# A change to a kernel

A Trainium2 kernel in Tile for eight cores. Each change is traced through the code before it is run; then its result is given, and at the end why.

## The inputs

From the reference program:

~~~python
D_MODEL = 2048
BATCH = 1
SEQ = 256
DEPTH = 2
MIX_WIDTH = D_MODEL
HEAD_DIM = 128
Q_BLOCK = 128
SB_WIDTH = MIX_WIDTH // 2
SB_HEADS = SB_WIDTH // HEAD_DIM
SC_WIDTH = MIX_WIDTH - SB_WIDTH
SC_GROUPS = SC_WIDTH // HEAD_DIM
CONV_WIDTH = 3
CHUNK = 128
SG_WIDTH = MIX_WIDTH // 2
SG_GROUP_DIM = 128
SG_GROUPS = SG_WIDTH // SG_GROUP_DIM
FOX_WIDTH = MIX_WIDTH - SG_WIDTH
FOX_HEADS = FOX_WIDTH // HEAD_DIM
IN_AB = 3 * SB_WIDTH + 3 * SC_WIDTH
IN_CD = 2 * SG_WIDTH + 3 * FOX_WIDTH + FOX_HEADS
D_FF = 5632
EPS = 1e-6
kernel_name = "hybrid_stickbreak_shortconv_chunkgmlp_fox_block"
_drawn_inputs = setup_float32
def setup_float32(seed: int = 0) -> dict:
    key = jax.random.key(0)
    ks = iter(jax.random.split(key, 32))
    f32 = jnp.float32
    def w(shape, fan_in):
        return jax.random.normal(next(ks), shape, f32) * (fan_in ** -0.5)
    def gain(n):
        return 1.0 + 0.02 * jax.random.normal(next(ks), (n,), f32)
    inp = {}
    inp["x"] = jax.random.normal(next(ks), (BATCH, SEQ, D_MODEL), f32)
    inp["l0_mix_norm_g"] = gain(D_MODEL)
    inp["l0_w_in"] = w((D_MODEL, IN_AB), D_MODEL)
    inp["l0_sc_conv_w"] = w((CONV_WIDTH, SC_WIDTH), CONV_WIDTH)
    inp["l0_w_out"] = w((MIX_WIDTH, D_MODEL), MIX_WIDTH)
    inp["l0_ffn_norm_g"] = gain(D_MODEL)
    inp["l0_ffn_up"] = w((D_MODEL, 2 * D_FF), D_MODEL)
    inp["l0_ffn_conv_w"] = w((CONV_WIDTH, 2 * D_FF), CONV_WIDTH)
    inp["l0_ffn_down"] = w((D_FF, D_MODEL), D_FF)
    inp["l1_mix_norm_g"] = gain(D_MODEL)
    inp["l1_w_in"] = w((D_MODEL, IN_CD), D_MODEL)
    inp["l1_fox_b_f"] = 1.0 + 0.5 * jax.random.normal(next(ks), (FOX_HEADS,), f32)
    inp["l1_sg_w"] = w((SG_GROUPS, CHUNK, CHUNK), CHUNK)
    inp["l1_sg_b"] = 1.0 + 0.1 * jax.random.normal(next(ks), (SG_GROUPS, CHUNK), f32)
    inp["l1_sg_norm_g"] = gain(SG_WIDTH)
    inp["l1_w_out"] = w((MIX_WIDTH, D_MODEL), MIX_WIDTH)
    inp["l1_ffn_norm_g"] = gain(D_MODEL)
    inp["l1_ffn_up"] = w((D_MODEL, 2 * D_FF), D_MODEL)
    inp["l1_ffn_conv_w"] = w((CONV_WIDTH, 2 * D_FF), CONV_WIDTH)
    inp["l1_ffn_down"] = w((D_FF, D_MODEL), D_FF)
    inp["final_norm_g"] = gain(D_MODEL)
    return inp
def setup_float32(seed=0):
    import zlib
    import numpy as np
    out = dict(_drawn_inputs(seed))
    spreads = {}
    factors = {'l0_ffn_norm_g': 4.036,
     'l1_mix_norm_g': 4.796,
     'l1_sg_norm_g': 72.167,
     'l1_ffn_norm_g': 23.494,
     'final_norm_g': 23.655,
     'l1_sg_b': 2.948,
     'l1_fox_b_f': 2.993}
    for name, (base, spread) in spreads.items():
        noise = np.random.default_rng([zlib.crc32(name.encode()), seed]).standard_normal(out[name].shape)
        drawn = base * np.exp(spread * noise) if base else spread * noise
        out[name] = __import__('jax').numpy.asarray(drawn.astype(out[name].dtype))
    for name, factor in factors.items():
        out[name] = (out[name] * factor).astype(out[name].dtype)
    return out
def setup_inputs():
    return {k: jnp.asarray(v).astype(jnp.bfloat16) for k, v in setup_float32(0).items()}
~~~

## The kernel

This version passes the check below. Parts that the changes do not touch are left out, as marked.

~~~python
from collections import deque
import concourse.bass as bass
from concourse import mybir
BF = mybir.dt.bfloat16
F32 = mybir.dt.float32
FR = mybir.dt.float32r
ALU = mybir.AluOpType
ACTF = mybir.ActivationFunctionType
AX = mybir.AxisListType
RG = [list(range(8))]
CORES = ("core_a", "core_b", "hbm")
P = 128
D = 2048
EPS = 1e-6
SCALE = 128 ** -0.5
NEG = -1e30
TAB_LOG = "natural_log_exp_and_others"
TAB_EXP = "exp_and_others"
GELU_A = 0.7978845608028654
# ... lines 20 to 25 stand in the diff
    def get(self):
        if self.val is None:
            self.val = self.make()
        return self.val
    def __getitem__(self, idx):
        return View(lambda: self.get()[idx], self.base, self.key + (str(idx),))
    def __getattr__(self, name):
        if name.startswith("_"):
            raise AttributeError(name)
        return lambda *a, **k: View(lambda: getattr(self.get(), name)(*a, **k), self.base, self.key + (name, str(a), str(k)))
class Pool:
    def __init__(self, pool):
        self.pool = pool
    def tile(self, *a, **k):
        return View(lambda: self.pool.tile(*a, **k))
def real(v):
    return v.get() if isinstance(v, View) else v
# ... lines 43 to 48 stand in the diff
        return self.ins
class Program:
    def __init__(self):
        self.steps = []
        self.last = None
    def add(self, eng, fn, a, k, after=(), group=None):
        if group is not None and self.last == group:
            self.steps[-1].calls.append((fn, a, k))
            return self.steps[-1]
        st = Step(eng, [(fn, a, k)], after)
# ... lines 59 to 65 stand in the diff
        for part in ORDER.split():
            first, _, n = part.partition("+")
            at += int(first)
            for _ in range(int(n or 0) + 1):
                res.append(at)
                at += 1
        return res
class Engine:
    def __init__(self, prog, eng, name):
        self.prog, self.eng, self.name = prog, eng, name
    def __getattr__(self, op):
        if op.startswith("_"):
            raise AttributeError(op)
        fn = getattr(self.eng, op)
        return lambda *a, after=(), **k: self.prog.add(self.name, fn, a, k, after)
# ... lines 81 to 95 left out
def kernel(tc, ins, outs):
    nc = tc.nc
    from contextlib import ExitStack
    with ExitStack() as es:
        _body(tc, nc, ins, outs, es)
def _body(tc, nc, ins, outs, es):
# ... lines 102 to 104 left out
    ap_ = es.enter_context(tc.sbuf_pool(name="ap", bufs=1))
    tp = es.enter_context(tc.sbuf_pool(name="tp", bufs=2))
# ... lines 107 to 110 left out
    nc.scalar.dma_start(out=prm0[:], in_=ins["l0_mix_norm_g"].rearrange("(k p) -> k p", p=P))
    xt = wp.tile([P, 2, D], BF, name="xt", tag="wd")
    nc.sync.dma_start(out=xt[:, 0, 0:1024], in_=x[0, 0:P, 0:1024])
    pid = nc.sync.partition_id()
    vpid = nc.vector.partition_id()
    quad = pid % 4
    side = pid // 4
    nc.scalar.preload_act_table_set(TAB_LOG)
# ... lines 119 to 124 stand in the diff
        return prog.add("P", nc.tensor.transpose, (out, in_, ident), {}, group=(id(out.base), "TR"))
    def bank(dt=F32):
        return pp.tile([P, 512 if dt == F32 else 1024], dt, name="bank", tag="bank")
    queue = deque()
    hist = []
    SYNC = mybir.DependencyInfo(mybir.DependencyClass.Sync, mybir.DependencyReason.DATA)
    def pump(n, gate=None):
        for i in range(min(n, len(queue))):
            out, in_ = queue.popleft()[1]
            after = hist[-3:-2] + ([gate] if gate is not None and i == 0 else [])
            hist.append(S.dma_start(out=out, in_=in_, after=after))
            trickle(1)
    def wload(out, in_, key):
        queue.append((key, (out, in_)))
    def need(key):
        while any(k == key for k, _ in queue):
# ... lines 141 to 143 left out
    xown = ap_.tile([P, 2, 256], BF, name="xown")
# ... lines 145 to 151 left out
    def small_dma(out, in_):
        with nc.allow_non_contiguous_dma(reason="small parameters"):
# ... lines 154 to 156 left out
    def trickle(n):
        for _ in range(min(n, len(small))):
            out, in_ = small.popleft()
            prog.add("S", small_dma, (out, in_), {})
# ... lines 161 to 177 left out
    S.dma_start(out=xt[:, 0, 1024:D], in_=x[0, 0:P, 1024:D])
    win0 = []
    for b in range(3):
        t = wp.tile([P, 16, 256], BF, name=f"win0{b}", tag=f"win{b}")
        for kh in range(2):
            src = ins["l0_w_in"][kh * 1024:(kh + 1) * 1024, bass.ds(side * 3072 + quad * 256 + b * 1024, 256)]
            S.dma_start(out=t[:, 8 * kh:8 * kh + 8, :], in_=src.rearrange("(k p) n -> p k n", p=P))
# ... lines 185 to 187 left out
        if b == 0:
            S.dma_start(out=xt[:, 1, :], in_=x[0, P:2 * P, :])
    def load_in1():
        tiles = [wp.tile([P, 16, 256], BF, name=f"win1{j}", tag=f"win{j}") for j in range(3)]
        res = {}
        for j, b in enumerate((1, 2, 3, 4, 0)):
            dst = tiles[j // 2][:, :, (j % 2) * P:(j % 2 + 1) * P]
            src = ins["l1_w_in"][:, bass.ds(pid * P + b * 1024, P)]
            for kh in range(2):
                wload(dst[:, 8 * kh:8 * kh + 8, :],
                      src[1024 * kh:1024 * (kh + 1), :].rearrange("(k p) n -> p k n", p=P), ("in", 1))
            res[b] = dst
# ... lines 200 to 206 left out
    def load_up(l):
        res = {}
        w = ins[f"l{l}_ffn_up"]
        for name, off, base, n in (("g1", 0, 0, 384), ("u1", 5632, 0, 384), ("g2", 0, 384, 320), ("u2", 5632, 384, 320)):
            t = wp.tile([P, 16, n], BF, name=f"up{l}{name}", tag=f"up{name}")
            for k in range(4):
                src = w[512 * k:512 * (k + 1), bass.ds(pid * 704 + off + base, n)]
                wload(t[:, 4 * k:4 * k + 4, :], src.rearrange("(k p) n -> p k n", p=P), (name, l))
# ... lines 215 to 223 left out
        for i in range(2):
            wload(t5[64 * i:64 * i + 64, :], w[640:704, 1024 * i:1024 * (i + 1)], ("down", l))
        return t, t5
    def cmask(name, init, fill, op, cm, pat, dt=F32):
        t = const.tile([P, P], dt, name=name)
        G.memset(t[:], init)
        G.affine_select(out=t[:], in_=t[:], compare_op=op, fill=fill, base=0,
                        pattern=[[pat, P]], channel_multiplier=cm)
# ... lines 232 to 238 stand in the diff
    epsc = const.tile([P, 1], F32, name="epsc")
    V.memset(epsc[:], D * EPS / 8)
    mhalf = const.tile([P, 1], F32, name="mhalf")
    V.memset(mhalf[:], -0.5)
    nones = const.tile([P, P], FR, name="nones")
    V.memset(nones[:].bitcast(F32), -1.0)
    ones1 = const.tile([P, 1], BF, name="ones1")
    V.memset(ones1[:], 1.0)
# ... lines 247 to 250 left out
    sel = const.tile([P, 2], F32, name="sel")
    V.tensor_copy(out=sel[:].unsqueeze(2), in_=sel8[:, :, bass.ds(vpid, 1)])
# ... lines 253 to 263 left out
    def send(dst, src, i, **k):
        cc = link["cc"]
        inc = cc.remote_dma_broadcast_einops(dst, src, remote_sem=cc.sems[i], **k)
        cc.wait_inc(cc.sems[i], inc, acquire=[dst])
    prog.add("X", open_link, [t[:] for t in recv_mix + recv_x + recv_y + recv_ss + recv_sf + recv_st], {})
    sems = iter(range(34))
    def gather(dst, src):
        return prog.add("X", send, (dst, src, next(sems)), dict(repeat="R p f -> S p R f"))
    def alltoall(dst, src):
        return prog.add("X", send, (dst, src, next(sems)), dict(rearrange="R p S f -> S p R f"))
    negk = cmask("negk", 0.0, NEG, ALU.is_gt, -1, 1, BF)
    tinc = rounded("tinc", cmask("tincb", -1.0, 0.0, ALU.is_ge, 1, -1, BF))
    xres = ap_.tile([P, 2, 256], F32, name="xres")
    def rstd_col(ss_ap):
        rc = tp.tile([P, 2], FR, name="rc")
        G.tensor_tensor(out=rc[:, 0:1], in0=ss_ap, in1=mhalf[:], op=ALU.pow)
        return rc
    def rstd_row(rc):
# ... lines 282 to 288 stand in the diff
        V.tensor_reduce(out=s[:], in_=ssg[:].rearrange("p r o -> p o r"), axis=AX.X, op=ALU.add)
        return s
    ssi = iter(recv_ss)
    prmT = const.tile([P, 32], F32, name="prmT")
    gown = {("ffn", 0): 19, ("mix", 1): 21, ("ffn", 1): 23}
    xg = [ap_.tile([P, 2, P], F32, name=f"xg{h}") for h in range(2)]
# ... lines 295 to 302 stand in the diff
        for s in range(2):
            d = V.scalar_tensor_tensor(out=pay[:, s, :], in0=delta[s], scalar=prmT[:, gi + s:gi + s + 1],
                                       in1=xg[h][:, s, :], op0=ALU.mult, op1=ALU.add)
            gather(recv_x[h][:, s], pay[:, s, :])
# ... lines 307 to 313 stand in the diff
            for s in range(2):
                mm(b[:, 0:1], lhsT=sq[:, s, :], rhs=ones1[:], start=(s == 0), stop=(s == 1), skip_group_check=True)
            if key[0] == "mix":
                for s in range(2):
                    mm(b[:, 8:16], lhsT=pay[:, s, :], rhs=wf[:, s, :], start=False, stop=(s == 1), skip_group_check=True)
                ssp = tp.tile([P, 8, 2], F32, name="ssf")
                A.activation(out=ssp[:, :, 0], in_=b[:, 0:1].to_broadcast([P, 8]), func=ACTF.Identity, bias=epsc[:])
                e = A.copy(out=ssp[:, :, 1], in_=b[:, 8:16])
                alltoall(dst[:], ssp[:])
            else:
                ssp = tp.tile([P, 2], F32, name="ssp")
                e = A.activation(out=ssp[:], in_=b[:, 0:1].to_broadcast([P, 2]), func=ACTF.Identity, bias=epsc[:])
                gather(dst[:], ssp[:])
            return e
        return dst, rest, d
    flat_x = recv_x[0][:].rearrange("p s r f -> p (s r f)").rearrange("p (r f) -> p r f", r=8)
    b = bank()
    for i in range(26):
        mm(b[:, 0:P], lhsT=identb[:], rhs=identb[:], start=True, stop=True)
    ut = ap_.tile([P, 11, 258], F32, name="ut")
    g0 = const.tile([P, 16], F32, name="g0")
    b = bank(BF)
    TR(b[:, 0:16], prm0[:], identb[0:16, 0:16])
    V.tensor_scalar(out=g0[:], in0=b[:, 0:16], scalar1=D ** 0.5, scalar2=None, op0=ALU.mult)
    hT, rst0, rcs = [], [None] * 2, []
    def xpose(h):
        t = wp.tile([P, 16, P], BF, name=f"hT{h}", tag=f"hT{h}")
        for c in range(2):
            b = bank(BF)
            for j in range(8):
                kb = c * 8 + j
                TR(b[:, j * P:(j + 1) * P], xt[:, h, kb * P:(kb + 1) * P], identb[:])
            V.tensor_tensor(out=t[:, c * 8:c * 8 + 8, :], in0=b[:].rearrange("p (k t) -> p k t", k=8),
                            in1=g0[:, c * 8:c * 8 + 8].unsqueeze(2).to_broadcast([P, 8, P]), op=ALU.mult)
        hT.append(t)
        junk = ut[:].rearrange("p a b -> p (a b)")[:, 0:D]
        ss = tp.tile([P, 1], F32, name="ss0")
        A.activation(out=junk, in_=xt[:, h, :], func=ACTF.Square, accum_out=ss[:])
        V.tensor_scalar(out=ss[:], in0=ss[:], scalar1=D * EPS, scalar2=None, op0=ALU.add)
        rcs.append(rstd_col(ss[:]))
    pqk = [bank(), bank()]
    pv = [bank(), bank()]
    def in0(h, blk, cb, kbs=range(16)):
        dst = pqk[h][:, (2 * blk + cb) * P:(2 * blk + cb + 1) * P] if blk < 2 else pv[h][:, cb * P:(cb + 1) * P]
        for kb in kbs:
# ... lines 359 to 367 stand in the diff
    def qk_evac(h):
        rb = rst0[h]
        q0t[h] = tp.tile([P, 2, P], BF, name="q")
        V.scalar_tensor_tensor(out=q0t[h][:], in0=v3(pqk[h][:, 0:256]), scalar=SCALE, in1=bc2(rb), op0=ALU.mult, op1=ALU.mult)
        k0t[h] = ap_.tile([P, 2, P], BF, name=f"k0{h}")
        V.tensor_tensor(out=k0t[h][:], in0=v3(pqk[h][:, 256:512]), in1=bc2(rb), op=ALU.mult)
    def v_evac(h):
        vTt[h] = tp.tile([P, 2, P], BF, name="vT")
        V.tensor_tensor(out=vTt[h][:], in0=v3(pv[h][:, 0:256]), in1=bc2(rst0[h]), op=ALU.mult)
    def v_tok(h):
        b = bank(BF)
# ... lines 379 to 385 stand in the diff
        first = True
        for hd in range(2):
            for kb in range(nb):
                sl = z[:, (hd * nb + kb) * P:(hd * nb + kb + 1) * P]
                mm(sl, lhsT=k0t[kb][:, hd, :], rhs=q0t[h][:, hd, :], start=first, stop=False, skip_group_check=True)
                first = False
            mm(sl, lhsT=identb[:], rhs=negk[:], start=False, stop=True, skip_group_check=True)
        n = 256 * nb
        az = ap_.tile([P, 512], F32, name="az")
        A.activation(out=az[:, 0:n], in_=z[:, 0:n], func=ACTF.Abs)
        A.activation(out=az[:, 0:n], in_=az[:, 0:n], func=ACTF.Exp, scale=-1.0)
        A.activation(out=az[:, 0:n], in_=az[:, 0:n], func=ACTF.Ln, bias=1.0)
        return az
    sp0 = [None] * 2
    def att_sp(h, az):
        n = 256 * (h + 1)
        sp = sp0[h] = ap_.tile([P, 512], FR, name="sp")
        V.scalar_tensor_tensor(out=sp[:, 0:n], in0=z0[h][:, 0:n], scalar=0.0, in1=az[:, 0:n], op0=ALU.max, op1=ALU.add)
    def att_cum(h):
        z, az = z0[h], sp0[h]
        nb = h + 1
        n = 256 * nb
        mm(z[:, 0:n], lhsT=tinc[:], rhs=az[:, 0:n], start=False, stop=True, skip_group_check=True)
        if h:
            for hd in range(2):
                mm(z[:, 2 * hd * P:(2 * hd + 1) * P], lhsT=nones[:], rhs=az[:, (2 * hd + 1) * P:(2 * hd + 2) * P],
# ... lines 412 to 452 stand in the diff
        b = bank(BF)
        TR(b[:, 0:32], prm[:], identb[0:32, 0:32])
        V.tensor_copy(out=prmT[:], in_=b[:, 0:32])
        V.tensor_scalar(out=prmT[:, 19:25], in0=b[:, 19:25], scalar1=D ** 0.5, scalar2=None, op0=ALU.mult)
        b = bank(BF)
        for h in range(2):
            for s in range(2):
                TR(b[:, (s * 2 + h) * P:(s * 2 + h + 1) * P], xown[:, h, s * P:(s + 1) * P], identb[:])
        V.tensor_copy(out=xres[:], in_=b[:, 0:512].rearrange("p (s t) -> p s t", s=2))
    cwh = const.tile([P, 66], F32, name="cwh")
    V.memset(cwh[:], 1.0)
    for l in range(2):
        V.memset(cwh[:, 30 * l + 15:30 * l + 30], 0.5)
    V.memset(cwh[64:P, 60:66], 0.5)
    cwT = const.tile([P, 66], F32, name="cwT")
# ... lines 468 to 474 stand in the diff
    wo0 = load_out(0)
    up0 = load_up(0)
    wdn0 = load_down(0)
    pump(6)
    def in0_pair(h, blk):
        for kh in range(2):
            for cb in range(2):
                in0(h, blk, cb, range(8 * kh, 8 * kh + 8))
    xpose(0)
    in0_pair(0, 0)
    rst0[0] = rstd_row(rcs[0])
    xpose(1)
    in0_pair(0, 1)
    qk_evac(0)
    in0(1, 0, 0)
    az0 = att_z(0)
    rst0[1] = rstd_row(rcs[1])
    conv_pre(0)
# ... lines 493 to 498 stand in the diff
    v_evac(0)
    conv_in(0)
# ... lines 501 to 508 stand in the diff
    in0(1, 2, 0)
    az1 = att_z(1)
    conv_pre(1)
    in0(1, 2, 1)
    v_evac(1)
    conv_in(1)
    convw()
    cw0, cw1 = 0, 1
# ... lines 517 to 519 left out
    def outproj(h, wo, kmap):
        res = []
        for cb in range(2):
            b = bank()
            for kb in range(16):
                R, s = kmap(kb)
                mm(b[:, 0:P], lhsT=wo[:, kb, cb * P:(cb + 1) * P], rhs=recv_mix[h][:, R, s * P:(s + 1) * P],
                   start=(kb == 0), stop=(kb == 15))
            res.append(b[:, 0:P])
        return res
    km0 = lambda kb: (kb // 2, kb % 2)
    km1 = lambda kb: (kb % 8, kb // 8)
    acts = []
    for h in range(2):
        t = ap_.tile([P, 6, P], BF, name=f"act{h}")
        acts.append(t)
# ... lines 536 to 539 left out
    def up_start(h, bk, w, cw):
        blocks = list(range(4 * bk, min(4 * bk + 4, 11)))
        return [h, bk, bank(), blocks, cw], w
    def up_part(op, js, hooks={}):
        (h, bk, b, blocks, cw), w = op
        def lhs(i, kb):
            if i == 10:
                return w["t"][:, kb, :]
            n = "gu"[i % 2]
            j = i // 2
            if j < 3:
                return w[n + "1"][:, kb, j * P:(j + 1) * P]
            return w[n + "2"][:, kb, (j - 3) * P:(j - 2) * P]
        for j in js:
            for kb in KB:
                mm(b[:, j * P:(j + 1) * P], lhsT=lhs(blocks[j], kb), rhs=recv_x[h][:, kb % 2, kb // 2, :],
                   start=(kb == 0), stop=(kb == 15), skip_group_check=True)
            if j in hooks:
                hooks[j]()
    def up_mm(h, bk, w, cw, hooks={}):
        op = up_start(h, bk, w, cw)
# ... lines 561 to 563 left out
    def up_ev0(st):
        h, bk, b, blocks, cw = st
        T = h * P
        nb = len(blocks)
        V.tensor_tensor(out=ut[:, 4 * bk:4 * bk + nb, 2 + T:2 + T + P],
                        in0=b[:, 0:nb * P].rearrange("p (j t) -> p j t", j=nb),
                        in1=rbs[h][:].unsqueeze(1).to_broadcast([P, nb, P]), op=ALU.mult)
    def up_tap0(st):
        h, bk, b, blocks, cw = st
# ... lines 573 to 579 stand in the diff
        for j, i in enumerate(blocks):
            V.scalar_tensor_tensor(out=c[:, j, :], in0=ut[:, i, T + k:T + k + P],
                                   scalar=tap(cw, i, k), in1=c[:, j, :],
                                   op0=ALU.mult, op1=ALU.add)
    def up_gate(st):
# ... lines 585 to 591 stand in the diff
            cv = c[:].rearrange("p (a b) t -> p a b t", b=2)
            gate(sg[:], cv[:, :, 0, :], cv[:, :, 1, :], acts[h][:, 2 * bk:2 * bk + 2, :])
# ... lines 594 to 607 stand in the diff
        up_taps(st, 2)
        up_gate(st)
    def up_ev(st):
        up_ev0(st)
        up_tap0(st)
        flush()
# ... lines 614 to 621 stand in the diff
            mm(b[:, j * P:(j + 1) * P], group=(id(b0.base), id(b1.base), j), lhsT=t5[64 * i:64 * i + 64, col:col + P],
               rhs=acts[h][64 * i:64 * i + 64, 5, :], start=False, stop=True, skip_group_check=True)
    def down(h, wd, units, bs):
        e = None
        for bk, k0, k1 in units:
            if bk not in bs:
                bs[bk] = bank()
            b = bs[bk]
            for j in range(4):
                nb = 4 * bk + j
                for kk in range(k0, min(k1, 5)):
                    mm(b[:, j * P:(j + 1) * P], lhsT=wd[0][:, kk, nb * P:(nb + 1) * P], rhs=acts[h][:, kk, :],
                       start=(kk == 0 and j == 0), stop=False, skip_group_check=True)
            if k1 == 6 and bk >= 2:
                for j in range(4):
                    pair(h, wd[1], (4 * (bk - 2) + j) * P, bs[bk - 2], b, j)
# ... lines 638 to 644 stand in the diff
        for s in range(2):
            b = bank()
            for r in range(8):
                mm(b[:, 0:P], lhsT=identb[:], rhs=recv_y[h][:, r, s * P:(s + 1) * P], start=(r == 0), stop=(r == 7))
            res.append(b[:, 0:P])
        return res
    G.memset(ut[:, :, 0:2], 0.0)
    negq = cmask("negq", 0.0, NEG, ALU.is_ge, 1, -1, BF)
    tgt = rounded("tgt", cmask("tgtb", 1.0, 0.0, ALU.is_gt, 1, -1, BF))
    tle = rounded("tle", cmask("tleb", -1.0, 0.0, ALU.is_ge, -1, 1, BF))
# ... lines 655 to 658 left out
    sgg = prmT[:, 27:28]
    m1 = [dict(), dict()]
    def wst():
        b = bank(BF)
        TR(b[:, 0:P], sgw[:], identb[:])
        V.tensor_tensor(out=wsT[:], in0=b[:, 0:P], in1=wmask[:], op=ALU.mult)
    def in1(h, ssg, ups):
        d = m1[h]
        bv, bu, b3 = bank(), bank(), bank()
        xk = lambda kb: recv_x[h][:, kb % 2, kb // 2, :]
        def tokmajor(dst, blk, start=True):
            for kb in KB:
                mm(dst, lhsT=xk(kb), rhs=win1[blk][:, kb, :], start=(start and kb == 0), stop=(kb == 15), skip_group_check=True)
        def featmajor(dst, blk, start=True):
            for kb in KB:
# ... lines 674 to 680 stand in the diff
        featmajor(b3[:, 0:P], 2)
        tot = ss_total(ssg)
        rc = rstd_col(tot[:, 0:1])
        up_ev0(ups)
        featmajor(b3[:, P:256], 3)
        rb = rstd_row(rc)
        rc = rc[:, 0:1].bitcast(F32)
        tokmajor(b3[:, 256:384], 4)
# ... lines 689 to 701 stand in the diff
        A.activation(out=fa[:], in_=fa[:], func=ACTF.Exp, scale=-1.0)
        A.activation(out=fa[:], in_=fa[:], func=ACTF.Ln, bias=1.0)
        up_tap0(ups)
        q = tp.tile([P, P], BF, name="q1")
        V.scalar_tensor_tensor(out=q[:], in0=b3[:, 0:P], scalar=SCALE, in1=rb[:], op0=ALU.mult, op1=ALU.mult)
        k = ap_.tile([P, P], BF, name=f"k1{h}")
        V.tensor_tensor(out=k[:], in0=b3[:, P:256], in1=rb[:], op=ALU.mult)
# ... lines 709 to 715 stand in the diff
            mm(lg[:, kb * P:(kb + 1) * P], lhsT=q[:], rhs=k1[kb][:], start=(kb == 0), stop=False, skip_group_check=True)
        mm(lg[:, h * P:(h + 1) * P], lhsT=identb[:], rhs=negq[:], start=False, stop=False, skip_group_check=True)
        featmajor(bu[:, 0:P], 0)
        for kb in range(h + 1):
            mm(lg[:, kb * P:(kb + 1) * P], lhsT=lf1[kb][:, 0:1].to_broadcast([P, P]), rhs=(tgt if kb == 0 else tle)[:],
               start=False, stop=True, skip_group_check=True)
        n = (h + 1) * P
        up_taps(ups, 1)
        nmx = tp.tile([P, 1], F32, name="nmx")
# ... lines 725 to 742 stand in the diff
        G.tensor_tensor(out=var[:], in0=var[:], in1=mhalf[:], op=ALU.pow)
        gu = ap_.tile([P, P], F32, name=f"gu{h}")
        gelu2(us[:], u2[:], u2[:], gu[:])
        d["vn"] = vn = tp.tile([P, P], BF, name="vn")
        V.tensor_scalar(out=vn[:], in0=gv[:], scalar1=mu[:], scalar2=var[:], op0=ALU.subtract, op1=ALU.mult)
        d.update(pb=pb_, gu=gu)
    def mix1_a(h):
        d = m1[h]
        n = (h + 1) * P
        tb = bank(BF)
# ... lines 753 to 759 stand in the diff
        for kb in range(h + 1):
# ... lines 761 to 767 stand in the diff
        gather(recv_mix[h][:], pay[:].rearrange("p s t -> p (s t)"))
        return e
    gB = ap_.tile([P, 256], F32, name="gB")
    V.tensor_scalar(out=gB[:], in0=gfin[:], scalar1=D ** 0.5, scalar2=None, op0=ALU.mult)
    hi, lo = [None, None], [None, None]
    ssl = [ap_.tile([P, 4], F32, name=f"ssl{h}") for h in range(2)]
    for h in range(2):
        V.memset(ssl[h][:], 0.0)
        V.memset(ssl[h][:, 2:3], D * EPS / 8)
# ... lines 777 to 787 stand in the diff
        tot = tp.tile([P, 1], F32, name="fsum")
        V.tensor_reduce(out=tot[:], in_=ssg[:].rearrange("p r o -> p (r o)"), axis=AX.X, op=ALU.add)
# ... lines 790 to 803 stand in the diff
    def y_send(h, key):
        ssx[h], rest[h], pay_done[h] = send_x(h, key, ysum(h))
    def units(k0, k1):
        return [(bk, k0, k1) for bk in range(4)]
# ... lines 808 to 816 stand in the diff
    win1.update(load_in1())
    wo1 = load_out(1)
    need(("u1", 0))
    a0 = up_start(0, 0, up0, cw0)
    up_part(a0, (0, 2, 1, 3))
    prep(0, ssx[0])
    up_ev0(a0[0])
    up_tap0(a0[0])
    out_send(1, wo0, km0, ("ffn", 0))
    need(("u2", 0))
# ... lines 827 to 885 left out
    need(("u2", 1))
# ... lines 887 to 896 left out
    split(0)
# ... lines 898 to 908 left out
    b = bank()
    for s in range(2):
        stream(b[:, s * P:(s + 1) * P], 0, s, lambda r: recv_y[0][:, r, s * P:(s + 1) * P], s == 0)
    pay = tp.tile([P, 256], BF, name="fpay")
    V.tensor_tensor(out=pay[:], in0=b[:, 0:256], in1=gB[:], op=ALU.mult)
    junk = tp.tile([P, 256], BF, name="fjunk")
    A.activation(out=junk[:], in_=b[:, 0:256], func=ACTF.Square, accum_out=ssl[0][:, 0:1])
    gather(flat_x, pay[:])
# ... lines 917 to 923 left out
    split(1)
# ... lines 925 to 931 left out
    for s in range(2):
        bb = {}
        width = 4 if s == 0 else 2
        for k0, k1 in ((0, 4), (4, 5)):
            for half in range(2):
                for j in range(4):
                    u, jj = j // width, j % width
                    if (half, u) not in bb:
                        bb[half, u] = bank()
                    nb = 2 * (4 * half + j) + s
                    for kk in range(k0, k1):
                        mm(bb[half, u][:, jj * P:(jj + 1) * P], lhsT=wdn1[0][:, kk, nb * P:(nb + 1) * P], rhs=acts[1][:, kk, :],
                           start=(kk == 0 and jj == 0), stop=False, skip_group_check=True)
        zs = wp.tile([P, 8, P], BF, name=f"zs{s}", tag=f"hT{s}")
        for j in range(4):
            u, jj = j // width, j % width
            pair(1, wdn1[1], (2 * j + s) * P, bb[0, u], bb[1, u], jj)
            if jj == width - 1:
# ... lines 950 to 959 stand in the diff
        stream(b[:, 0:P], 1, s, lambda r: recv_z[s][:, r, :], True)
        pay = tp.tile([P, 256], BF, name="fpay")
        V.tensor_tensor(out=pay[:, 0:P], in0=b[:, 0:P], in1=gB[:, s * P:(s + 1) * P], op=ALU.mult)
        junk = tp.tile([P, 256], BF, name="fjunk")
        A.activation(out=junk[:, 0:P], in_=b[:, 0:P], func=ACTF.Square, accum_out=ssl[1][:, s:s + 1])
        gather(recv_f[s], pay[:, 0:P])
    gather(recv_sf[1][:], ssl[1][:])
    finish(1, recv_sf[1], recv_mix[1][:].rearrange("p a b -> p (a b)").rearrange("p (s r f) -> p s r f", s=2, r=8))
    table = TAB_LOG
    for i in prog.order():
        st = prog.steps[i]
        if st.eng == "A":
            want = TABLE.get(st.calls[0][2].get("func"), (table,))
# ... lines 973 to 975 left out
        ins_ = st.issue()
        for other in st.after:
            tc.add_manual_dep(ins_.ins, other.ins.ins.name, SYNC, reason="exchange first")
~~~

## The check

Each version is built for the chip and then run in the instruction-level simulator with its race detector on. The run must end, and the outputs must be finite and agree with the reference within bounds. A version can fail by a data race, a semaphore race, a deadlock, NaN or inf, wrong values, a read of memory that it has not written, or a refusal by the build. The simulator fills memory that was never written with NaN and refuses most reads of bytes that still belong to an earlier tile. Tile gives a tile its slot at its first write; tiles of one tag take their slots in the order in which the code first writes them, while other ready work may be reordered; a deadlock over slots is found when the kernel is built. The race detector takes semaphore waits and drains, with what follows from them, as order. Queue order serves between TensorE's matmuls and transposes, except in the row-tile case below; on another engine it does not order a compute instruction's write after an earlier compute instruction's read, whatever the distance. It also counts as data races, when nothing orders them, two engines on one PSUM bank and 32-partition quadrant, reads included; two matmuls from different row tiles of one tiling mode into one bank and quadrant; and two Pool instructions in which different Q7 cores both read or both write the same 16 partitions, the cores being counted from each operand's start partition. A wait on an engine's compute instruction covers its earlier compute instructions. Most reads of SBUF or PSUM bytes last written under another tensor's name are refused, padding included.

## Change 1, to the kernel above

~~~diff
--- before.py
+++ after.py
@@ -20,6 +20,7 @@
 GELU_B = 0.044715
 TABLE = {ACTF.Ln: (TAB_LOG,), ACTF.Exp: (TAB_LOG, TAB_EXP), ACTF.Tanh: (TAB_EXP,)}
 ORDER = ""
+ENGINES = ""
 class View:
     def __init__(self, make, base=None, key=()):
         self.make, self.val, self.base, self.key = make, None, base or self, key
@@ -43,6 +44,7 @@
 class Step:
     def __init__(self, eng, calls, after=()):
         self.eng, self.calls, self.after, self.ins = eng, calls, list(after), None
+        self.forms = None
     def issue(self):
         for fn, a, k in self.calls:
             self.ins = fn(*[real(v) for v in a], **{n: real(v) for n, v in k.items()})
@@ -59,7 +61,15 @@
         self.steps.append(st)
         self.last = group
         return st
+    def either(self, forms):
+        st = self.add(*forms[0])
+        st.forms = [(e, [(fn, a, k)]) for e, fn, a, k in forms]
+        return st
     def order(self):
+        for part in ENGINES.split():
+            i, _, f = part.partition(":")
+            st = self.steps[int(i)]
+            st.eng, st.calls = st.forms[int(f)]
         if not ORDER:
             return list(range(len(self.steps)))
         res, at = [], 0
@@ -119,6 +129,22 @@
     prog = Program()
     const, wp, rp, ap_, tp, pp = [Pool(p_) for p_ in (const, wp, rp, ap_, tp, pp)]
     V, A, G, S = [Engine(prog, e, n) for e, n in ((nc.vector, "V"), (nc.scalar, "A"), (nc.gpsimd, "G"), (nc.sync, "S"))]
+    def copy(out, in_, engs="AV"):
+        fns = dict(A=nc.scalar.copy, V=nc.vector.tensor_copy, G=nc.gpsimd.tensor_copy)
+        return prog.either([(e, fns[e], (), dict(out=out, in_=in_)) for e in engs])
+    def scaled(out, in_, by, engs="AV"):
+        forms = dict(A=(nc.scalar.activation, dict(out=out, in_=in_, func=ACTF.Copy, scale=by)),
+                     V=(nc.vector.tensor_scalar, dict(out=out, in0=in_, scalar1=by, scalar2=None, op0=ALU.mult)),
+                     G=(nc.gpsimd.tensor_scalar, dict(out=out, in0=in_, scalar1=by, scalar2=None, op0=ALU.mult)))
+        return prog.either([(e, forms[e][0], (), forms[e][1]) for e in engs])
+    def times(out, in0, in1, engs="VG"):
+        fns = dict(V=nc.vector.tensor_tensor, G=nc.gpsimd.tensor_tensor)
+        return prog.either([(e, fns[e], (), dict(out=out, in0=in0, in1=in1, op=ALU.mult)) for e in engs])
+    def square(out, in_, engs="AV", **k):
+        forms = dict(A=(nc.scalar.activation, dict(out=out, in_=in_, func=ACTF.Square)),
+                     V=(nc.vector.tensor_tensor, dict(out=out, in0=in_, in1=in_, op=ALU.mult)),
+                     G=(nc.gpsimd.tensor_tensor, dict(out=out, in0=in_, in1=in_, op=ALU.mult)))
+        return prog.either([(e, forms[e][0], (), forms[e][1]) for e in engs])
     def mm(out, group=None, **k):
         return prog.add("P", nc.tensor.matmul, (out,), k, group=group or (id(out.base), out.key))
     def TR(out, in_, ident):
@@ -232,7 +258,7 @@
         return t
     def rounded(name, t):
         r = const.tile([P, P], FR, name=name)
-        V.tensor_copy(out=r[:], in_=t[:])
+        copy(r[:], t[:], "VG")
         return r
     identb = cmask("identb", 0.0, 1.0, ALU.not_equal, 1, -1, BF)
     identf = rounded("identf", identb)
@@ -282,7 +308,7 @@
         b = bank()
         mm(b[:, 0:P], lhsT=rc[:, 0:1].to_broadcast([P, P]), rhs=identf[:], start=True, stop=True)
         rb = tp.tile([P, P], F32, name="rb")
-        A.copy(out=rb[:], in_=b[:, 0:P])
+        copy(rb[:], b[:, 0:P])
         return rb
     def ss_total(ssg):
         s = tp.tile([P, 2], F32, name="sstot")
@@ -295,8 +321,7 @@
     toks = lambda h: slice(h * P, (h + 1) * P)
     def prescale(h, key):
         for s in range(2):
-            A.activation(out=xg[h][:, s, :], in_=xres[:, s, toks(h)], func=ACTF.Copy,
-                         scale=prmT[:, gown[key] + s:gown[key] + s + 1])
+            scaled(xg[h][:, s, :], xres[:, s, toks(h)], prmT[:, gown[key] + s:gown[key] + s + 1], "AGV")
     def send_x(h, key, delta):
         pay = tp.tile([P, 2, P], BF, name="xpay")
         gi = gown[key]
@@ -307,7 +332,7 @@
         for s in range(2):
             V.tensor_tensor(out=xres[:, s, toks(h)], in0=delta[s], in1=xres[:, s, toks(h)], op=ALU.add)
         sq = tp.tile([P, 2, P], BF, name="sq")
-        A.activation(out=sq[:], in_=xres[:, :, toks(h)], func=ACTF.Square)
+        square(sq[:], xres[:, :, toks(h)], "AVG")
         dst = next(ssi)
         def rest():
             b = bank()
@@ -359,9 +384,9 @@
             mm(dst, lhsT=win0[blk][:, kb, cb * P:(cb + 1) * P], rhs=hT[h][:, kb, :],
                start=(kb == 0 and cb == 0 and blk != 1), stop=(kb == 15), skip_group_check=True)
     q0t, k0t, v0t, a0t, z0 = [None] * 2, [None] * 2, [None] * 2, [None] * 2, [None] * 2
-    vTt, payA, rsq = [None] * 2, [None] * 2, [None] * 2
-    cx = ap_.tile([P, 2, 2 + 256], F32, name="cx")
-    V.memset(cx[:, :, 0:2], 0.0)
+    vTt = [None] * 2
+    cx = ap_.tile([P, 2, 2 + 256], FR, name="cx")
+    V.memset(cx[:, :, 0:2].bitcast(F32), 0.0)
     scw = lambda s, j: prmT[:, 3 * s + j:3 * s + j + 1]
     bc2 = lambda t: t[:].unsqueeze(1).to_broadcast([P, 2, P])
     v3 = lambda ap: ap.rearrange("p (s t) -> p s t", t=P)
@@ -379,7 +404,7 @@
         for hd in range(2):
             TR(b[:, hd * P:(hd + 1) * P], vTt[h][:, hd, :], identb[:])
         v0t[h] = ap_.tile([P, 2, P], BF, name=f"v0{h}")
-        A.copy(out=v0t[h][:], in_=v3(b[:, 0:256]))
+        scaled(v0t[h][:], v3(b[:, 0:256]), sel[:, 0:1])
     def att_z(h):
         z = z0[h] = bank()
         nb = h + 1
@@ -412,41 +437,44 @@
                    start=False, stop=True, skip_group_check=True)
         a0t[h] = ap_.tile([P, 512], BF, name="a0")
         A.activation(out=a0t[h][:, 0:n], in_=z[:, 0:n], func=ACTF.Exp)
+    o0 = [None, None]
     def att_av(h):
         nb = h + 1
-        o = bank()
+        o = o0[h]
         for hd in range(2):
             for kb in range(nb):
-                mm(o[:, hd * P:(hd + 1) * P], lhsT=v0t[kb][:, hd, :], rhs=a0t[h][:, (hd * nb + kb) * P:(hd * nb + kb + 1) * P],
-                   start=(kb == 0), stop=(kb == nb - 1), skip_group_check=True)
-        payA[h] = ap_.tile([P, 2, P], F32, name="payA")
-        A.activation(out=payA[h][:], in_=v3(o[:, 0:256]), func=ACTF.Copy, scale=sel[:, 0:1])
-    cvy = [None, None]
+                mm(o[:, hd * P:(hd + 1) * P], group=("av", h, hd), lhsT=v0t[kb][:, hd, :],
+                   rhs=a0t[h][:, (hd * nb + kb) * P:(hd * nb + kb + 1) * P],
+                   start=False, stop=(kb == nb - 1), skip_group_check=True)
     gcb = [None, None]
+    taps0 = {}
+    def conv_taps():
+        for q in range(2):
+            for j in range(3):
+                t = taps0[q, j] = ap_.tile([P, P], FR, name=f"dg{q}{j}")
+                G.tensor_scalar(out=t[:], in0=identb[:], scalar1=scw(q, j), scalar2=sel[:, 1:2], op0=ALU.mult, op1=ALU.mult)
     def conv_pre(h):
         rb2 = tp.tile([P, P], F32, name="rb2")
-        V.tensor_tensor(out=rb2[:], in0=rst0[h][:], in1=rst0[h][:], op=ALU.mult)
+        times(rb2[:], rst0[h][:], rst0[h][:])
         gc = ap_.tile([P, 2, P], F32, name="gc")
         V.tensor_tensor(out=gc[:], in0=v3(pqk[h][:, 256:512]), in1=bc2(rb2), op=ALU.mult)
         gb = ap_.tile([P, 2, P], F32, name="gb")
         V.scalar_tensor_tensor(out=gb[:], in0=v3(pqk[h][:, 0:256]), scalar=sel[:, 1:2], in1=bc2(rst0[h]), op0=ALU.mult, op1=ALU.mult)
+        A.activation(out=gb[:], in_=gb[:], func=ACTF.Identity, bias=sel[:, 0:1])
         gcb[h] = gc, gb
     def conv_in(h):
         T = h * P
         V.tensor_tensor(out=cx[:, :, 2 + T:2 + T + P], in0=v3(pv[h][:, 0:256]), in1=gcb[h][0][:], op=ALU.mult)
-        y = cvy[h] = tp.tile([P, 2, P], F32, name="yc")
-        for s in range(2):
-            A.activation(out=y[:, s, :], in_=cx[:, s, T:T + P], func=ACTF.Copy, scale=scw(s, 0))
     def conv_mid(h):
         T = h * P
-        y = cvy[h]
-        for j in (1, 2):
-            for s in range(2):
-                V.scalar_tensor_tensor(out=y[:, s, :], in0=cx[:, s, T + j:T + j + P], scalar=scw(s, j), in1=y[:, s, :], op0=ALU.mult, op1=ALU.add)
-        V.tensor_tensor(out=y[:], in0=y[:], in1=gcb[h][1][:], op=ALU.mult)
+        o = o0[h] = bank()
+        for q in range(2):
+            for j in range(3):
+                mm(o[:, q * P:(q + 1) * P], lhsT=taps0[q, j][:], rhs=cx[:, q, T + j:T + j + P],
+                   start=(q == 0 and j == 0), stop=False, skip_group_check=True)
     def mix_send(h):
         pay = tp.tile([P, 2, P], BF, name="mpay")
-        d = V.tensor_tensor(out=pay[:], in0=cvy[h][:], in1=payA[h][:], op=ALU.add)
+        d = V.tensor_tensor(out=pay[:], in0=v3(o0[h][:, 0:256]), in1=gcb[h][1][:], op=ALU.mult)
         gather(recv_mix[h][:], pay[:].rearrange("p s t -> p (s t)"))
         return d
     def load_params():
@@ -468,7 +496,7 @@
     def convw():
         b = bank(BF)
         TR(b[:, 0:66], cwsrc[:], identb[0:66, 0:66])
-        V.tensor_tensor(out=cwT[:], in0=b[:, 0:66], in1=cwh[:], op=ALU.mult)
+        times(cwT[:], b[:, 0:66], cwh[:], "V")
     def tap(l, i, c):
         at = 30 * l + 15 * (i % 2) + 5 * c + i // 2 if i < 10 else 60 + 3 * l + c
         return cwT[:, at:at + 1]
@@ -493,6 +521,7 @@
     in0(1, 0, 1)
     att_sp(0, az0)
     load_params()
+    conv_taps()
     in0(0, 2, 0)
     att_cum(0)
     in0(0, 2, 1)
@@ -501,8 +530,8 @@
     in0(1, 1, 0)
     v_tok(0)
     in0(1, 1, 1)
+    conv_mid(0)
     att_av(0)
-    conv_mid(0)
     pump(3, mix_send(0))
     prescale(0, ("ffn", 0))
     qk_evac(1)
@@ -573,7 +602,7 @@
         c = tp.tile([P, 4, P], F32, name="cv")
         st.append(c)
         for j, i in enumerate(blocks):
-            A.activation(out=c[:, j, :], in_=ut[:, i, h * P:h * P + P], func=ACTF.Copy, scale=tap(cw, i, 0))
+            scaled(c[:, j, :], ut[:, i, h * P:h * P + P], tap(cw, i, 0), "AVG")
     def up_taps(st, k):
         h, bk, b, blocks, cw, c = st
         T = h * P
@@ -585,7 +614,7 @@
         h, bk, b, blocks, cw, c = st
         sg = tp.tile([P, 2, P], F32, name="sg")
         def gate(th, g, u, out):
-            G.tensor_tensor(out=u, in0=g, in1=u, op=ALU.mult)
+            times(u, g, u, "GV")
             A.activation(out=th, in_=g, func=ACTF.Tanh, scale=0.5)
             pend.append((th, u, out))
         if bk < 2:
@@ -594,14 +623,14 @@
         else:
             ct = tp.tile([64, P], F32, name="ct")
             gate(sg[:, 0, :], c[:, 0, :], c[:, 1, :], acts[h][:, 4, :])
-            A.copy(out=ct[:], in_=c[64:128, 2, :])
+            copy(ct[:], c[64:128, 2, :], "AVG")
             gate(sg[0:64, 1, :], c[0:64, 2, :], ct[:], acts[h][0:64, 5, :])
     def flush():
         for th, gu, out in pend:
             V.scalar_tensor_tensor(out=out, in0=th, scalar=1.0, in1=gu, op0=ALU.add, op1=ALU.mult)
         for h in range(2):
             if any(out.base is acts[h].base and len(out.key) and "slice(0, 64" in out.key[0] for _, _, out in pend):
-                V.tensor_copy(out=acts[h][64:P, 5, :], in_=acts[h][0:64, 5, :])
+                copy(acts[h][64:P, 5, :], acts[h][0:64, 5, :], "VGA")
         pend.clear()
     def up_rest(st):
         up_taps(st, 1)
@@ -614,8 +643,8 @@
         up_rest(st)
     def tail_copy(w, l):
         need(("u2", l))
-        V.tensor_copy(out=w["t"][:, :, 0:64], in_=w["g2"][:, :, 256:320])
-        V.tensor_copy(out=w["t"][:, :, 64:128], in_=w["u2"][:, :, 256:320])
+        copy(w["t"][:, :, 0:64], w["g2"][:, :, 256:320], "VAG")
+        copy(w["t"][:, :, 64:128], w["u2"][:, :, 256:320], "VAG")
     ysend = [wp.tile([P, 8, 256], BF, name=f"ys{h}", tag=f"hT{h}") for h in range(2)]
     def pair(h, t5, col, b0, b1, j):
         for i, b in enumerate((b0, b1)):
@@ -638,7 +667,7 @@
                 for c in (bk - 2, bk):
                     dst = ysend[h][:, 2 * c:2 * c + 2, :]
                     src = bs[c][:].rearrange("p (r f) -> p r f", r=2)
-                    e = A.copy(out=dst, in_=src) if c >= 2 else V.tensor_copy(out=dst, in_=src)
+                    e = copy(dst, src, "AV" if c >= 2 else "VA")
         return e
     def ysum(h):
         res = []
@@ -674,7 +703,7 @@
                 mm(dst, lhsT=win1[blk][:, kb, :], rhs=xk(kb), start=(start and kb == 0), stop=(kb == 15), skip_group_check=True)
         def gelu2(xs, x2, th, out, **kw):
             V.tensor_scalar(out=x2, in0=x2, scalar1=GELU_B, scalar2=1.0, op0=ALU.mult, op1=ALU.add)
-            V.tensor_tensor(out=x2, in0=x2, in1=xs, op=ALU.mult)
+            times(x2, x2, xs)
             A.activation(out=th, in_=x2, func=ACTF.Tanh, scale=GELU_A)
             V.scalar_tensor_tensor(out=out, in0=th, scalar=1.0, in1=xs, op0=ALU.add, op1=ALU.mult, **kw)
         tokmajor(bv[:, 0:P], 1)
@@ -689,13 +718,13 @@
         gv = ap_.tile([P, P], F32, name=f"gv{h}")
         stt = tp.tile([P, 2], F32, name="stt")
         vs, v2 = ap_.tile([P, P], F32, name="vs"), ap_.tile([P, P], F32, name="v2")
-        A.activation(out=vs[:], in_=bv[:, 0:P], func=ACTF.Copy, scale=rc)
+        scaled(vs[:], bv[:, 0:P], rc)
         A.activation(out=v2[:], in_=bv[:, 0:P], func=ACTF.Square, scale=rc)
         f = tp.tile([P, 1], F32, name="f")
         V.scalar_tensor_tensor(out=f[:], in0=tot[:, 1:2], scalar=rc, in1=bfc[:], op0=ALU.mult, op1=ALU.add)
         flush()
         gelu2(vs[:], v2[:], v2[:], gv[:], accum_out=stt[:, 0:1])
-        A.activation(out=v2[:], in_=gv[:], func=ACTF.Square, accum_out=stt[:, 1:2])
+        A.activation(out=v2[:], in_=gv[:], func=ACTF.Square, scale=1.0 / 32, accum_out=stt[:, 1:2])
         gather(recv_st[h][:], stt[:])
         fa = tp.tile([P, 1], F32, name="fa")
         A.activation(out=fa[:], in_=f[:], func=ACTF.Abs)
@@ -709,7 +738,7 @@
         lf = ap_.tile([P, 1], FR, name=f"lf{h}")
         V.scalar_tensor_tensor(out=lf[:], in0=f[:], scalar=0.0, in1=fa[:], op0=ALU.min, op1=ALU.subtract)
         vv = ap_.tile([P, P], BF, name=f"vv{h}")
-        V.tensor_scalar(out=vv[:], in0=b3[:, 256:384], scalar1=rc, scalar2=None, op0=ALU.mult)
+        scaled(vv[:], b3[:, 256:384], rc, "VA")
         k1[h], lf1[h], vv1[h] = k, lf, vv
         lg = bank()
         for kb in range(h + 1):
@@ -725,18 +754,20 @@
         V.tensor_reduce(out=nmx[:], in_=lg[:, 0:n], axis=AX.X, op=ALU.max, negate=True)
         us, u2 = ap_.tile([P, P], F32, name="us"), ap_.tile([P, P], F32, name="u2")
         V.tensor_tensor(out=us[:], in0=bu[:, 0:P], in1=rb[:], op=ALU.mult)
-        p = ap_.tile([P, 256], F32, name="pexp")
+        pb_ = tp.tile([P, 256], BF, name="pb")
         sm = tp.tile([P, 1], F32, name="sm")
-        A.activation(out=p[:, 0:n], in_=lg[:, 0:n], func=ACTF.Exp, bias=nmx[:], accum_out=sm[:])
-        A.activation(out=u2[:], in_=us[:], func=ACTF.Square)
-        V.reciprocal(out=sm[:], in_=sm[:])
-        pb_ = tp.tile([P, 256], BF, name="pb")
-        V.tensor_scalar(out=pb_[:, 0:n], in0=p[:, 0:n], scalar1=sm[:], scalar2=None, op0=ALU.mult)
+        A.activation(out=pb_[:, 0:n], in_=lg[:, 0:n], func=ACTF.Exp, bias=nmx[:], accum_out=sm[:])
+        square(u2[:], us[:], "AVG")
+        rs = tp.tile([P, 2], FR, name="rs")
+        V.reciprocal(out=rs[:, 0:1], in_=sm[:])
+        mm(lg[:, 384:512], lhsT=rs[:, 0:1].to_broadcast([P, P]), rhs=identf[:], start=True, stop=True, skip_group_check=True)
+        d["rs"] = rsb = tp.tile([P, P], F32, name="rsb")
+        copy(rsb[:], lg[:, 384:512])
         tot2 = tp.tile([P, 2], F32, name="tot")
         V.tensor_reduce(out=tot2[:], in_=recv_st[h][:].rearrange("p r s -> p s r"), axis=AX.X, op=ALU.add)
         var = tp.tile([P, 1], F32, name="var")
         V.scalar_tensor_tensor(out=var[:], in0=tot2[:, 0:1], scalar=1.0 / 1024 ** 2, in1=tot2[:, 0:1], op0=ALU.mult, op1=ALU.mult)
-        V.scalar_tensor_tensor(out=var[:], in0=tot2[:, 1:2], scalar=1.0 / 1024, in1=var[:], op0=ALU.mult, op1=ALU.subtract)
+        V.tensor_tensor(out=var[:], in0=tot2[:, 1:2], in1=var[:], op=ALU.subtract)
         V.tensor_scalar(out=var[:], in0=var[:], scalar1=0.0, scalar2=4 * EPS, op0=ALU.max, op1=ALU.add)
         mu = tp.tile([P, 1], F32, name="mu")
         V.tensor_scalar(out=mu[:], in0=tot2[:, 0:1], scalar1=1.0 / 1024, scalar2=None, op0=ALU.mult)
@@ -753,7 +784,7 @@
         for kb in range(h + 1):
             TR(tb[:, kb * P:(kb + 1) * P], d["pb"][:, kb * P:(kb + 1) * P], identb[:])
         d["pT"] = pT = tp.tile([P, 256], BF, name="pT")
-        A.copy(out=pT[:, 0:n], in_=tb[:, 0:n])
+        copy(pT[:, 0:n], tb[:, 0:n])
     def mix1_b(h):
         d = m1[h]
         o = bank()
@@ -761,7 +792,7 @@
             mm(o[:, 0:P], lhsT=vv1[kb][:], rhs=d["pT"][:, kb * P:(kb + 1) * P], start=(kb == 0), stop=(kb == h), skip_group_check=True)
         mm(o[:, P:256], lhsT=d["vn"][:], rhs=wsT[:], start=True, stop=True, skip_group_check=True)
         pay = tp.tile([P, 2, P], BF, name="mpay")
-        A.copy(out=pay[:, 1, :], in_=o[:, 0:P])
+        V.tensor_tensor(out=pay[:, 1, :], in0=o[:, 0:P], in1=d["rs"][:], op=ALU.mult)
         m2 = tp.tile([P, P], F32, name="m2")
         V.scalar_tensor_tensor(out=m2[:], in0=o[:, P:256], scalar=sgg, in1=sgb[:], op0=ALU.mult, op1=ALU.add)
         e = V.scalar_tensor_tensor(out=pay[:, 0, :], in0=m2[:], scalar=0.5, in1=d["gu"][:], op0=ALU.mult, op1=ALU.mult)
@@ -777,11 +808,12 @@
     def split(h):
         hi[h] = ap_.tile([P, 2, P], BF, name=f"hi{h}")
         lo[h] = ap_.tile([P, 2, P], BF, name=f"lo{h}")
-        A.copy(out=hi[h][:], in_=xres[:, :, toks(h)])
-        V.tensor_tensor(out=lo[h][:], in0=xres[:, :, toks(h)], in1=hi[h][:], op=ALU.subtract)
+        copy(hi[h][:], xres[:, :, toks(h)], "AVG")
+        prog.either([(n, e.tensor_tensor, (), dict(out=lo[h][:], in0=xres[:, :, toks(h)], in1=hi[h][:], op=ALU.subtract))
+                     for n, e in (("V", nc.vector), ("G", nc.gpsimd))])
     def stream(dst, h, s, recv, start):
         for i, t in enumerate((hi[h], lo[h])):
-            mm(dst, lhsT=t[:, s, :], rhs=identb[:], start=(start and i == 0), stop=False, skip_group_check=True)
+            mm(dst, group=("stream", h, s), lhsT=t[:, s, :], rhs=identb[:], start=(start and i == 0), stop=False, skip_group_check=True)
         for r in range(8):
             mm(dst, lhsT=recv(r), rhs=identb[:], start=False, stop=(r == 7), skip_group_check=True)
     def finish(h, ssg, part):
@@ -790,14 +822,13 @@
         rs = rstd_col(tot[:])[:, 0:1].bitcast(F32)
         o = wp.tile([P, D], BF, name=f"o{h}", tag=f"win{h}")
         o4 = o[:].rearrange("p (r s f) -> p s r f", r=8, s=2)
-        for c in range(2):
-            q = slice(4 * c, 4 * c + 4)
-            if h == 1 and c == 1:
-                A.activation(out=o4[:, 0, q], in_=part[:, 0, q], func=ACTF.Copy, scale=rs)
-                V.tensor_scalar(out=o4[:, 1, q], in0=part[:, 1, q], scalar1=rs, scalar2=None, op0=ALU.mult)
+        for n, (c0, c1) in enumerate(((0, 2), (2, 5), (5, 8))):
+            if n == 0:
+                V.tensor_scalar(out=o4[:, :, c0:c1], in0=part[:, :, c0:c1], scalar1=rs, scalar2=None, op0=ALU.mult)
             else:
-                V.tensor_scalar(out=o4[:, :, q], in0=part[:, :, q], scalar1=rs, scalar2=None, op0=ALU.mult)
-            S.dma_start(out=outs[0][0, h * P:(h + 1) * P, 1024 * c:1024 * (c + 1)], in_=o[:, 1024 * c:1024 * (c + 1)])
+                for s in range(2):
+                    scaled(o4[:, s, c0:c1], part[:, s, c0:c1], rs, "VA" if s else "AV")
+            S.dma_start(out=outs[0][0, h * P:(h + 1) * P, 256 * c0:256 * c1], in_=o[:, 256 * c0:256 * c1])
     ssx, rest, pay_done = {}, {}, {}
     def out_send(h, wo, km, key):
         ssx[h], rest[h], pay_done[h] = send_x(h, key, outproj(h, wo, km))
@@ -808,9 +839,9 @@
     out_send(0, wo0, km0, ("ffn", 0))
     pump(3, pay_done[0])
     att_cum(1)
+    conv_mid(1)
     att_av(1)
     rest[0]()
-    conv_mid(1)
     pump(4, mix_send(1))
     trickle(100)
     wst()
@@ -950,10 +981,7 @@
                 for half in range(2):
                     dst = zs[:, 4 * half + u * width:4 * half + (u + 1) * width, :]
                     src = bb[half, u][:, 0:width * P].rearrange("p (r f) -> p r f", r=width)
-                    if half:
-                        A.copy(out=dst, in_=src)
-                    else:
-                        V.tensor_copy(out=dst, in_=src)
+                    copy(dst, src, "AV" if half else "VA")
         alltoall(recv_z[s], zs[:])
     for s in range(2):
         b = bank()
~~~

### Trace

1. The hunks in order.
- `ENGINES`, `forms`, `either` and `order` add a switch of engine per step. `copy`, `scaled`, `times` and `square` become helpers.
- `rounded`, `rstd_row`, `prescale` and `send_x` now go through the helpers.
- `cx` becomes FR, and `payA`, `cvy` and `rsq` go.
- `v0t` is scaled by `sel[:, 0:1]`.
- `att_av` accumulates into `o0[h]`, which `conv_mid` opens with six FR matmuls against new tiles `dg{q}{j}`. `gb` gains a bias, and `mix_send` reads PSUM.
- `conv_taps()` is called after `load_params()`, and `conv_mid` moves ahead of `att_av` for both halves.
- `up_tap0`, `up_gate`, `flush`, `tail_copy`, `down`, `convw`, `split` and the `zs` evacuation use the helpers.
- In `in1`, `stt` gets scale 1/32, `pexp` goes, and `rs` and `rsb` appear, with a matmul into `lg[:, 384:512]`.
- `mix1_b` multiplies by `d["rs"]`.
- `stream` gets a group key, and `finish` sends three pieces.

2. The switch. `ENGINES = ""` gives an empty `split()`, so every step keeps its first form. `self.add(*forms[0])` unpacks (eng, fn, a, k), which matches `add`. The first letters reproduce the old engines: "AGV" in `prescale` is A, "GV" in `gate` is G, "VA" for `vv` is V, and `copy(dst, src, "AV" if c >= 2 else "VA")` keeps A and V. The table loop reads `calls[0][2].get("func")`: `nc.scalar.copy` has none, and Copy is not in `TABLE`, as before. `copy` returns a Step, so `e` still works as a gate.

3. Group keys. `("av", h, hd)` and `("stream", h, s)` only decide which calls share one Step. With `ORDER` empty the steps run in the order written, and calls join only the last step. Nothing moves.

4. Does `conv_mid` use the accumulate bits rightly? For h=0, the first trip q=0, j=0 has `start=True` on columns 0:128, which clears the bits of the whole bank over all four quadrants. Trips j=1, 2 add. For q=1, j=0, `start=False` meets clear bits at 128:256 and overwrites; j=1, 2 add. Then `att_av` hd=0, kb=0 adds at 0:128, and hd=1 at 128:256. For h=1 there are two kb trips per head, all adding. The Trainium skill's PSUM page states this rule: without `first_mm` a matmul adds where the bit is set and overwrites where it is clear. No second `start=True` falls in that bank before `mix_send`.

5. Could q=1 overtake the clearing matmul? Both q read `cx` slices written by one `conv_in` instruction. The `dg0*` tiles are written before `dg1*` on G in code order, so the q=0 operands are never the later ones. `att_av` overlaps each column range it adds to, so it follows the conv writes there.

6. The algebra of `sel`. Attention is multiplied by sel0 through `v0t`, the taps by sel1, and `gb` becomes gb·sel1 + sel0. With sel = (1, 0), o = attention and gb = 1; with (0, 1), o = conv and the gate is the old gb. This needs sel to hold 0 and 1; the lines filling `sel8` are left out. The old sum `cvy + payA` used the same selection, which fits a one-hot pair. On the conv cores `a0t` times a zero `v0t` is zero if `a0t` is finite; the old code multiplied the finished sum by the same zero, so an infinity would already have shown as NaN.

7. Who writes each new operand? `cx[:, :, 0:2]` is written by the memset through `bitcast(F32)`, the form `nones` uses. Columns 2..129 come from `conv_in(0)` and 130..257 from `conv_in(1)`. `conv_mid(0)` reads T+j to T+j+P: 0..127, 1..128, 2..129. `conv_mid(1)` reads 128..255 up to 130..257. All are written by then, and `conv_in(1)` sits in the code before `conv_mid(1)`. Odd starts are multiples of 4 bytes, which the Trainium skill's SBUF page accepts. Both matmul operands are FR.

8. `conv_taps` reads `prmT` columns 0 to 5, written in `load_params()` just before it, plus `identb` and `sel`, all SBUF. The two pointer scalars are both F32. G already writes FR in `rstd_col`. All operands start at partition 0, so each Q7 core stays on its own partitions.

9. Slots. `gb` has one slot: the h=1 tile is first written in `conv_pre(1)`, after `mix_send(0)`, the last reader of the h=0 tile. `gc` is read in `conv_in(0)`, earlier still. Is a bank cycle possible? `o0[0]` lives from `conv_mid(0)` to `mix_send(0)`, and no bank is opened between. `o0[1]` spans the bank of `rest[0]()`; the V multiply that frees `o0[1]` does not depend on that bank. No cycle appears.

10. Space: six `dg` tiles add 3072 B and `rsb` 1024 B, with `rs` a padded 64 B; `payA` frees 1024, `yc` 2048 and `pexp` 1024. Growth is about 64 B; the total cannot be formed.

11. `lg[:, 384:512]` with `start=True` clears the bits of the whole `lg` bank. Is anything still accumulating there? For h=1 the logits occupy 0:256, and their last matmul precedes `nmx`. The new matmul needs `rs`, which needs `sm`, which the Exp writes while reading `lg`; Exp needs `nmx`, V's read. So the PE write follows both readers, and data in 0:256 is not needed afterwards. The A copy into `rsb` waits for the matmul. V reaches the reciprocal without waiting on that copy, so no loop.

12. Orientation: out[m, n] = Σ rs[k]·identf[k, n] = rs[n]. In `mix1_b`, `o[:, 0:P]` is [feature, query], from `vv1` as lhsT and `pT` [key, query]. The multiply by 1/sm per query column is right. One PSUM input and one SBUF input is legal on VectorE. Unnormalised BF values lie at or below 1, and `sm` is F32; `fjunk` already pairs BF output with an F32 accumulator. `rs[:, 1]` is never read.

13. The variance: `stt[:, 1]` is Σ(gv/32)² = Σgv²/1024, and `var = tot2[:, 1:2] - var` drops the matching factor. `tot2[:, 0]` keeps its 1/1024² and 1/1024. Consistent.

14. `finish`: pieces (0,2), (2,5), (5,8) cover r = 0..7. The row of `o` is (r s f), 256 elements per r, so the DMA columns 0:512, 512:1280 and 1280:2048 match. V writes both s for the first; A takes s=0 and V s=1 after that. Each DMA covers exactly the written bytes.

15. Leftovers: the printed lines no longer use `payA`, `cvy` or `pexp`. `mix_send` still returns the V step that gates `pump`.

16. Weighing: no fault was found. The riskiest new access is `att_av` accumulating into a bank opened by FR matmuls; `start=(q == 0 and j == 0)`, once per bank and ahead of `att_av`, closes it. Residual doubt lies in the build's view of the FR operands and in unseen space. The forecast is that the version will pass.

Verdict before the run: it passes the check (chance of passing: 86 in 100).

### Result

The version was refused by the build.

~~~text
ValueError: Not accumulating in float32! This might be a precision bug. Fix or silence `with nc.allow_low_precision(reason=...):`
~~~

## Trying a fix

The message refuses an instruction whose result is not float32; it names no line. The printed lines narrow it down. A BF output beside an F32 accumulator already builds with `fjunk`, FR outputs of `G.tensor_tensor` and `V.scalar_tensor_tensor` build in `rstd_col` and `att_sp`, and every `tensor_reduce` still writes F32. What change 1 makes new is `V.reciprocal(out=rs[:, 0:1], in_=sm[:])`, where `rs` is FR; the old reciprocal wrote the F32 tile `sm`. That is likely the refused call. The repair can compute the reciprocal in F32 and must still give the broadcast matmul an FR operand that an instruction rounded. Returning the reciprocal to `sm` and copying it into `rs`, as `rounded` does for constants, supplies both; a bitcast of the output would leave it unrounded. No other printed reciprocal exists.

~~~diff
--- before.py
+++ after.py
@@ -760,5 +760,6 @@
         square(u2[:], us[:], "AVG")
         rs = tp.tile([P, 2], FR, name="rs")
-        V.reciprocal(out=rs[:, 0:1], in_=sm[:])
+        V.reciprocal(out=sm[:], in_=sm[:])
+        V.tensor_copy(out=rs[:, 0:1], in_=sm[:])
         mm(lg[:, 384:512], lhsT=rs[:, 0:1].to_broadcast([P, P]), rhs=identf[:], start=True, stop=True, skip_group_check=True)
         d["rs"] = rsb = tp.tile([P, P], F32, name="rsb")
~~~

The reciprocal is again the F32 in-place form of the passing kernel, and the copy into an FR tile is the form `rounded` uses for `tinc`, there from BF. No tile or space is added; one V step more per half feeds the same matmul, and Tile orders it after the reciprocal. What remains is that the message names no line, so the new FR `tensor_scalar` in `conv_taps` stays a lesser suspect, and later checks have not yet been reached. Chance of passing: 82 in 100.

The patched version passed the check.

The run confirms that the FR output of `V.reciprocal` was the refused write, since that hunk alone changed, and that `conv_taps` needed nothing. The patched version was not run on a chip. The patch meets the build's check: the reciprocal is written in F32 and a copy gives `mm` its FR operand. It does not keep F32 precision up to the matmul, since `mm` still reads a value rounded to FR; the Trainium skill's VectorE page gives the engine's arithmetic as FP32 internally in any case. So the patch answers the build's guard, and no wrong value was shown in the refused form. It gives up no part of the change, but adds one V instruction per half and puts it before `mm`.

## Why change 1 failed

The rule comes from the build's own message and the passing run: this instruction's output is to be float32 unless low precision is allowed expressly. Before the change, `V.reciprocal(out=sm[:], in_=sm[:])` wrote F32 in place, and the normalisation was a per-partition scalar, so no FR operand was needed. Steps are recorded first, so the refusal comes when the closing loop reaches `st.issue()`. The copy that writes FR is the form `rounded` already builds with.

On a chip. The build refuses this version, so no program exists and nothing reaches a chip.

The trace in hindsight. What steps 11 and 12 say of order and orientation holds; what they miss is the refused instruction, and the false conclusion is step 16's "no fault was found" with its forecast. Step 11 used the reciprocal only for ordering ("V reaches the reciprocal without waiting on that copy"). Step 12 looked at precision only on the Exp, which the patched version keeps. The output type of `V.reciprocal` was never put against the build, although the check lists a refusal by the build among the ways to fail.

The diff showed the difference: the removed line wrote `sm`, the added one writes `rs`. No printed line of the kernel before the change has a reciprocal writing FR, so the FR write by `G.tensor_tensor` that step 8 leaned on was no precedent for it. Step 16 kept "the build's view of the FR operands" as residual doubt without naming an instruction.

Step 2's sentence that the first letters reproduce the old engines is too wide: in `finish`, as step 14 says, A now takes s=0 of the last two pieces for both halves, where the old code used A only for h=1 and c=1. That did not cause the refusal. Step 5's sentence that both q read `cx` slices written by one `conv_in` instruction is also too narrow: as step 7 shows, `conv_mid(0)` reads the memset's columns 0 and 1 too, and `conv_mid(1)` reads columns 128 and 129 from `conv_in(0)`. Both q still depend on the same writers of `cx`, and step 5's conclusion on order stands because both q write one bank of one tile, `o`, where two TensorE instructions get queue order.

To carry over. When a change turns an operation's output from F32 to float32r, check that very operation against the builder's low-precision check. Other operations that write float32r without complaint are no precedent. Where the builder objects, either compute in F32 and round with a copy, as here, or, if the lower precision is intended and harmless, allow it expressly with a reason, as the message offers.
